# A change to a kernel

A Trainium2 kernel in Tile. Each change is traced through the code before it is run; then its result is given, and at the end why.

## The inputs

From the reference program:

~~~python
D_MODEL = 1024
BATCH = 1
SEQ = 512
DEPTH = 2
CHUNK = 64
Q_BLOCK = 128
HEAD_DIM = 64
ROPE_DIM = HEAD_DIM // 4
ROPE_THETA = 500000.0
RMS_EPS = 1e-6
A_HEADS = D_MODEL // (2 * HEAD_DIM)
A_WIDTH = A_HEADS * HEAD_DIM
B_HEADS = D_MODEL // (4 * HEAD_DIM)
B_QK_WIDTH = B_HEADS * 2 * HEAD_DIM
B_VDIM = 2 * HEAD_DIM
B_WIDTH = B_HEADS * B_VDIM
C_WIDTH = D_MODEL // 2
CONV_W = 3
D_HEADS = D_MODEL // (2 * HEAD_DIM)
D_WIDTH = D_HEADS * HEAD_DIM
D_LEFT_CHUNKS = 8
D_BAND = (D_LEFT_CHUNKS + 1) * CHUNK
REL_CLIP = 128
X_HEADS = 4
X_HEAD_DIM = D_MODEL // X_HEADS
N_MEM = 256
D_FF = 2816
N_EVEN = (DEPTH + 1) // 2
N_ODD = DEPTH // 2
EVEN_SIZES = (A_WIDTH, A_WIDTH, A_WIDTH, A_HEADS, B_QK_WIDTH, B_QK_WIDTH, B_WIDTH)
ODD_SIZES = (C_WIDTH, C_WIDTH, C_WIDTH, D_WIDTH, D_WIDTH, D_WIDTH)
EVEN_IN = 3 * A_WIDTH + A_HEADS + 2 * B_QK_WIDTH + B_WIDTH
ODD_IN = 3 * C_WIDTH + 3 * D_WIDTH
EVEN_MIX = A_WIDTH + B_WIDTH
ODD_MIX = C_WIDTH + D_WIDTH
def setup_inputs(seed: int = 0) -> dict:
    key = jax.random.key(seed)
    ks = jax.random.split(key, 24)
    f32 = jnp.float32
    def dense(k, shape):
        return jax.random.normal(k, shape, f32) * shape[-2] ** -0.5
    def gain(k, shape):
        return 1.0 + 0.05 * jax.random.normal(k, shape, f32)
    x = jax.random.normal(ks[0], (BATCH, SEQ, D_MODEL), f32)
    mem = jax.random.normal(ks[1], (BATCH, N_MEM, D_MODEL), f32)
    offset = jax.random.randint(ks[2], (BATCH, 1), 0, MAX_POS_OFFSET, dtype=jnp.int32)
    positions = offset + jnp.arange(SEQ, dtype=jnp.int32)[None, :]
    return {
        'x': x,
        'mem': mem,
        'positions': positions,
        'ln_gains': gain(ks[3], (DEPTH, 5, D_MODEL)),
        'ffn1_w_in': dense(ks[4], (DEPTH, D_MODEL, 2 * D_FF)),
        'ffn1_w_out': dense(ks[5], (DEPTH, D_FF, D_MODEL)),
        'ffn2_w_in': dense(ks[6], (DEPTH, D_MODEL, 2 * D_FF)),
        'ffn2_w_out': dense(ks[7], (DEPTH, D_FF, D_MODEL)),
        'even_w_in': dense(ks[8], (N_EVEN, D_MODEL, EVEN_IN)),
        'even_f_bias': jax.random.uniform(ks[9], (N_EVEN, A_HEADS), f32, 1.0, 5.0),
        'even_qk_gains': gain(ks[10], (N_EVEN, 4, HEAD_DIM)),
        'even_lambda': 0.1 * jax.random.normal(ks[11], (N_EVEN, 4, HEAD_DIM), f32),
        'even_subln_gain': gain(ks[12], (N_EVEN, B_VDIM)),
        'even_w_out': dense(ks[13], (N_EVEN, EVEN_MIX, D_MODEL)),
        'odd_w_in': dense(ks[14], (N_ODD, D_MODEL, ODD_IN)),
        'odd_conv_w': jax.random.normal(ks[15], (N_ODD, CONV_W, C_WIDTH), f32) * CONV_W ** -0.5,
        'odd_qk_gains': gain(ks[16], (N_ODD, 2, HEAD_DIM)),
        'odd_rel_bias': 0.5 * jax.random.normal(ks[17], (N_ODD, D_HEADS, 2 * REL_CLIP + 1), f32),
        'odd_w_out': dense(ks[18], (N_ODD, ODD_MIX, D_MODEL)),
        'x_w_q': dense(ks[19], (DEPTH, D_MODEL, D_MODEL)),
        'x_w_kv': dense(ks[20], (DEPTH, D_MODEL, 2 * D_MODEL)),
        'x_qk_gains': gain(ks[21], (DEPTH, 2, X_HEAD_DIM)),
        'x_w_o': dense(ks[22], (DEPTH, D_MODEL, D_MODEL)),
    }
def setup_inputs(seed=0):
    import zlib
    import numpy as np
    out = dict(_drawn_inputs(seed))
    spreads = {}
    factors = {'odd_qk_gains': 8.0, 'x_qk_gains': 5.691}
    for name, (base, spread) in spreads.items():
        noise = np.random.default_rng([zlib.crc32(name.encode()), seed]).standard_normal(out[name].shape)
        drawn = base * np.exp(spread * noise) if base else spread * noise
        out[name] = jnp.asarray(drawn.astype(out[name].dtype))
    for name, factor in factors.items():
        out[name] = (out[name] * factor).astype(out[name].dtype)
    return out
~~~

## The kernel

This version passes the check below. Parts that the changes do not touch are left out, as marked.

~~~python
import math
from contextlib import ExitStack
import concourse.bass as bass
import concourse.tile as tile
from concourse import mybir
from concourse._compat import with_exitstack
from concourse.masks import make_identity
F32 = mybir.dt.float32
F32R = mybir.dt.float32r
BF16 = mybir.dt.bfloat16
I32 = mybir.dt.int32
AF = mybir.ActivationFunctionType
# ... lines 13 to 15 left out
DRAM = bass.MemoryType.DRAM
P = 128
D = 1024
KD = D // P
S = 512
NT = S // P
NMEM = 256
# ... lines 23 to 28 stand in the diff
ROPE_DIM = 16
INV_FREQ = (1.0, 0.1939227432012558, 0.03760603070259094, 0.007292664609849453,
            0.0014142135623842478, 0.00027424818836152554, 5.3182957344688475e-05,
# ... lines 32 to 34 left out
TWO_PI_C = 2.0 * math.pi - TWO_PI_A - TWO_PI_B
# ... lines 36 to 39 left out
WMAX = 1024
# ... lines 41 to 44 left out
class Event:
    def __init__(self, n=1):
        self.n = n
    @property
    def on(self):
        return self.n <= 0
    def count(self, k=1):
        self.n -= k
    def set(self):
        self.n = 0
class Token:
    def __init__(self, n):
        self.n = n
    def give(self, k=1):
        self.n += k
class Need:
    def __init__(self, aps=(), tags=()):
        self.aps, self.tags = aps, tags
class Slack:
    def __init__(self, us):
        self.us = us
class Engine:
    def __init__(self, sch, eng, name):
        self.sch, self.eng, self.name = sch, eng, name
    def __getattr__(self, method):
        fn = getattr(self.eng, method)
        sch, name = self.sch, self.name
# ... lines 72 to 82 left out
    def __init__(self, sch, pool, bufs):
        self.sch, self.pool, self.bufs = sch, pool, bufs
    def tile(self, shape, dtype, tag, name, bufs=None):
        return self.sch.tile(self.pool, tag, bufs or self.bufs, shape, dtype, name)
class Sched:
# ... lines 88 to 90 left out
    def __init__(self):
        self.t = {"pe": 0.0, "act": 0.0, "dve": 0.0, "pool": 0.0, "dma": 0.0}
        self.ready, self.used, self.rings, self.free, self.bank = {}, {}, {}, {}, {}
        self.tasks = []
        self.seq = 0
    def keys(self, ap):
        step = ap.ap[0][0]
        off = ap.offset % step if step else ap.offset
        end = off + sum((n - 1) * abs(st) for st, n in ap.ap[1:])
# ... lines 100 to 104 left out
    def tile(self, pool_, tag, bufs, shape, dtype, name):
        t = pool_.tile(shape, dtype, tag=tag, name=name, bufs=bufs)
        ring = self.rings.setdefault(tag, [])
        n = t.tensor.name
        if len(ring) >= bufs:
            self.free[n] = self.used.get(ring.pop(0), 0.0)
        ring.append(n)
        return t
# ... lines 113 to 115 left out
    def price(self, eng, method, outs, ins):
        n = 1
        for st, c in outs[0].ap[1:]:
            n *= c
        m = 1
        for st, c in (ins[0].ap[1:] if ins else ()):
            m *= c
        if eng == "pe":
# ... lines 124 to 130 stand in the diff
            cost = n / 1200.0 + 0.093 * (len(ins) + len(outs) - 1)
            if ins[0].space == PSUM:
                cost -= 0.045
        elif eng == "dve":
            fast = method in ("tensor_scalar", "tensor_copy") and ins[0].space != PSUM
            cost = max(n, m) / (1920.0 if fast else 960.0) + 0.068
            if any(ap.shape[-1] == 1 for ap in ins[1:]):
                cost += 0.06
        elif eng == "pool":
            cost = 0.09 + n * 0.0021 if ins else 0.1 + n * 0.0003
            if method == "tensor_scalar":
                cost = 0.09 + n * 0.004
            if len(ins) > 1 and ins[1].tensor.name.startswith("mhalf"):
                cost = 0.3 + n * 0.164
# ... lines 145 to 159 left out
        end = start + cost
# ... lines 161 to 170 left out
    def add(self, gen, prio):
        self.tasks.append([prio, self.seq, gen, None])
        self.tasks.sort(key=lambda t: t[:2])
        self.seq += 1
# ... lines 175 to 184 left out
        for tag, bufs in w.tags:
            t = max(t, self.tag_free(tag, bufs))
        return t + self.PE_LAG - self.AHEAD
    def run(self):
        while self.tasks:
# ... lines 190 to 197 left out
            else:
                assert first is not None, "every task waits for another"
# ... lines 200 to 208 left out
def tile_trunk(ctx: ExitStack, tc: tile.TileContext, a: dict, out: bass.AP, nsteps: int = 8):
    nc = tc.nc
    sch = Sched()
# ... lines 212 to 214 left out
    sync, swdge = Engine(sch, nc.sync, "dma"), Engine(sch, nc.gpsimd, "swdge")
    cp = ctx.enter_context(tc.tile_pool(name="const", bufs=1))
    wp = Pool(sch, ctx.enter_context(tc.tile_pool(name="wp", bufs=3)), 3)
    sp = ctx.enter_context(tc.tile_pool(name="slots", bufs=9))
    tp = Pool(sch, ctx.enter_context(tc.tile_pool(name="tmp", bufs=2)), 2)
    pm = Pool(sch, ctx.enter_context(tc.tile_pool(name="pm", bufs=3, space=PSUM)), 3)
    psS = Pool(sch, ctx.enter_context(tc.tile_pool(name="ps_s", bufs=2, space=PSUM)), 2)
# ... lines 222 to 224 left out
    def f(t):
        return t.bitcast(F32)
    gains = cp.tile([P, 10 * KD], F32, name="gains")
# ... lines 228 to 233 left out
    nc.scalar.activation(cp.tile([P, 8], F32, name="table"), mhalf, AF.Copy)
    causal = cp.tile([P, P], BF16, name="causal")
    chunked = cp.tile([P, P], BF16, name="chunked")
    def const(name, shape, dtype=F32):
        return cp.tile([P] + list(shape), dtype, name=name)
    e_gcol = const("e_gcol", [4])
    o_gcol, x_gcol, xg2 = const("o_gcol", [2]), const("x_gcol", [8]), const("xg2", [4])
    subln, conv_w, f_bias = const("subln", [1]), const("conv_w", [12]), const("f_bias", [1])
    pos_i, inv = const("pos_i", [NT], I32), const("inv", [8])
# ... lines 243 to 304 stand in the diff
            self.i += 1
            yield self.ready[i]
            return self.parts.pop(i)
        def first(self, j, p):
# ... lines 309 to 316 stand in the diff
            if gcol is None:
                act.activation(hi, src, AF.Copy)
            else:
                act.activation(hi, src, AF.Identity, scale=gcol)
        yield Need([p[0] for p in parts])
        for hi, lo, src, gcol in parts:
            if gcol is None:
# ... lines 324 to 327 left out
    def split(hi, lo, src, gcol=None):
        yield from splits((hi, lo, src, gcol))
# ... lines 330 to 340 left out
        ps = yield from turn_bank("ss")
# ... lines 342 to 349 left out
        ps = yield from turn_bank("rb")
# ... lines 351 to 354 left out
    class Norm:
        def __init__(self, idx, want_row=True, first=False):
            self.first = first
            self.idx = idx
            self.hi, self.lo = [None] * KD, [None] * KD
            self.want_row = want_row
# ... lines 361 to 371 stand in the diff
            yield from split(hi, lo, x[d], gains[:, self.idx * KD + d:self.idx * KD + d + 1])
            self.hi[d], self.lo[d] = hi, lo
            self.fed[d].set()
        def sums(self):
            for d in range(KD):
                yield self.fed[d]
                yield Need([self.lo[d]])
                if d == 0:
                    self.acc = tp.tile([P, S], F32, tag="acc", name="acc", bufs=1)
                    act.activation(self.acc, x[d], AF.Square)
                else:
                    yield tok_sq
                    sq = tp.tile([P, S], F32, tag="sq", name="sq", bufs=3)
# ... lines 385 to 389 left out
        def finish(self):
# ... lines 391 to 394 left out
            self.col_ev.set()
            if self.want_row:
                yield Need([self.col])
                rb = yield from row_bcast(self.col)
                self.row = tp.tile([P, S], F32, tag="rrow", name="rrow", bufs=1)
                act.activation(self.row, rb, AF.Copy)
# ... lines 401 to 411 stand in the diff
        pool_, tag, tok, need = bank
        yield tok
        yield Need((), [need])
        ps = pool_.tile([P, 512], F32, tag=tag, name="ps_m")
        for k in range(KD):
            yield nrm.fed[k]
# ... lines 418 to 424 stand in the diff
        yield tok_s2
        for bank in (BANK_M, BANK_S):
            res.append(bank[0].tile([P, 512], F32, tag=bank[1], name="ps_m"))
        for k in range(KD):
            yield nrm.fed[k]
            c = slice(k * P, (k + 1) * P)
            for j, ps in enumerate(res):
                hi, lo = yield from W.first(j, 2 * k // KD)
                yield Need([nrm.lo[k], lo[:, c]])
                mm3(ps, hi[:, c], lo[:, c], nrm.hi[k], nrm.lo[k], k == 0, k == KD - 1)
        W.give()
        W.give()
    class Tokens:
        def __init__(self, nrm):
            self.nrm = nrm
        def there(self, k):
            yield self.nrm.fed[k]
            yield Need([self.nrm.lo[k]])
# ... lines 443 to 446 left out
    def proj_tok(src, ntt, evac):
        ps = []
        for c in range(2):
            hi, lo = yield from W.get()
            yield Need([hi, lo])
            for t in range(ntt):
                if c == 0 and t % 2 == 0:
                    yield tok_m
                    yield Need((), [M])
                    ps.append(pm.tile([P, 512], F32, tag="m", name="ps_m"))
                o = ps[t // 2][:, (t % 2) * 256:(t % 2 + 1) * 256]
                for kk in range(4):
                    k = 4 * c + kk
                    yield from src.there(k)
                    w = slice(kk * 256, (kk + 1) * 256)
                    mm3(o, src.hi(k, t), src.lo(k, t), hi[:, w], lo[:, w],
                        k == 0 and t % 2 == 0, k == KD - 1 and t % 2 == 1)
# ... lines 464 to 470 stand in the diff
            dve.scalar_tensor_tensor(out=x[d], in0=ps, scalar=scale, in1=x[d],
                                     op0=ALU.mult, op1=ALU.add)
            tok.give()
            if done is not None:
# ... lines 475 to 482 stand in the diff
                left[g] = nd * nk
            hi, lo = ws[g]
            pool_, tag, tok, need = BANK_S if spare and d % 2 else BANK_M
            if i0 == 0:
                yield tok
                yield Need((), [need])
# ... lines 489 to 498 stand in the diff
            if i1 == nk:
                sch.add(evac(ps.pop(d), d, tok), 0)
    def slot(shape, name, dtype=F32R):
# ... lines 502 to 511 stand in the diff
            yield tok_gs
            yield Need([ps, nrm.row])
            gs = tp.tile([P, S], F32, tag="gs", name="gs")
            dve.tensor_tensor(gs, ps, nrm.row, ALU.mult)
            tok_m.give()
            yield Need([gs])
# ... lines 518 to 524 stand in the diff
            us = tp.tile([P, S], F32, tag="us", name="us", bufs=3)
            dve.tensor_tensor(us, ps, nrm.row, ALU.mult)
            tok_s2.give()
            yield pair[0]
            gs = pair[1]
            yield Need([gs])
# ... lines 531 to 559 stand in the diff
            q3 = q.rearrange("p t (h e) -> p (t h) e", e=HD)
            yield Need([sq])
            ss = tp.tile([P, 8], F32, tag="qss", name="qss")
            dve.tensor_reduce(ss, sq.rearrange("p t (h e) -> p (t h) e", e=HD), AX.X, ALU.add)
            tok_sq.give()
# ... lines 565 to 567 left out
            if rope is not None:
                h8 = ROPE_DIM // 2
                t1 = tp.tile([P, 2, 4, ROPE_DIM], F32, tag="rp1", name="rp1", bufs=1)
                t2 = tp.tile([P, 2, 4, ROPE_DIM], F32, tag="rp2", name="rp2", bufs=1)
# ... lines 572 to 596 left out
            q = tp.tile([P, 2, 256], F32, tag="qe", name="qe")
            sq = tp.tile([P, 2, 256], F32, tag="sq", name="qsq", bufs=3)
# ... lines 599 to 616 left out
        done = Event(2 * NT)
# ... lines 618 to 624 left out
                sb = tp.tile([P, 512], F32, tag="gs", name="sb")
# ... lines 626 to 661 left out
        parts = []
        def turn(blocks):
            ps = yield from turn_bank("ps_pt")
            ph = tp.tile([P, 512], F32R, tag="ph", name="ph")
            pl = tp.tile([P, 512], F32R, tag="pl", name="pl")
# ... lines 667 to 686 left out
        yield from turn([(0, t) for t in range(4)])
        yield from turn([(1, t) for t in range(1, 4)])
# ... lines 689 to 701 left out
            r.append((half, tp.tile([P, 1280], F32, tag="P", name="P" + n),
                      tp.tile([P, NT], F32, tag="l", name="l" + n, bufs=4)))
# ... lines 704 to 734 left out
        (_, p1, l1), (_, p0, l0) = heads
# ... lines 736 to 756 left out
        os = tp.tile([P, S], F32, tag="os", name="os", bufs=1)
        sq = tp.tile([P, S], F32, tag="sq", name="osq", bufs=3)
# ... lines 759 to 780 left out
        z = tp.tile([8, S], F32, tag="gs", name="fz")
        b = tp.tile([8, S], F32, tag="us", name="fb", bufs=3)
        m = tp.tile([8, S], F32, tag="sq", name="fm", bufs=3)
# ... lines 784 to 794 left out
        swdge.dma_start(out=cd, in_=b)
        for tok in (tok_gs, tok_us, tok_sq):
# ... lines 797 to 799 left out
    def setup(after):
# ... lines 801 to 804 left out
                           compare_op=ALU.is_ge, fill=BIG)
        pool.memset(chunked, 0.0)
# ... lines 807 to 814 stand in the diff
        swdge.dma_start(out=pos_i, in_=a["positions"])
        swdge.dma_start(out=e_gcol, in_=a["even_gcol"])
        swdge.dma_start(out=e_grow, in_=a["even_grow"].broadcast_to([P, 2, HD]))
        swdge.dma_start(out=o_gcol, in_=a["odd_gcol"])
        swdge.dma_start(out=x_gcol, in_=a["x_gcol"])
        swdge.dma_start(out=subln, in_=a["subln"])
        swdge.dma_start(out=conv_w, in_=a["conv_w"])
        swdge.dma_start(out=f_bias[:8], in_=a["f_bias"])
# ... lines 823 to 826 left out
        act.mul(e_grow[:, 0, :], e_grow[:, 0, :], -0.125)
        pool.memset(e_gcol[0:ROPE_DIM, 2:4], 1.0)
        pool.memset(e_gcol[HD:HD + ROPE_DIM, 2:4], 1.0)
        act.mul(subln, subln, 1.0 - LAMBDA_INIT)
# ... lines 831 to 837 stand in the diff
        dve.tensor_reduce(sm, pr, AX.X, ALU.add)
        act.activation(sm, sm, AF.Exp)
        dve.scalar_tensor_tensor(out=lam, in0=sm[:, 0:1], scalar=LAMBDA_INIT, in1=sm[:, 1:2],
                                 op0=ALU.add, op1=ALU.subtract)
# ... lines 842 to 861 left out
        for i, (cg, sg) in enumerate((rope_q, rope_k)):
            g = e_grow[:, i:i + 1, :]
            pool.tensor_tensor(cg, cos_t, g[:, :, :ROPE_DIM].to_broadcast([P, NT, ROPE_DIM]), ALU.mult)
            pool.tensor_tensor(sg[:, :, :h8], sin_t[:, :, :h8],
# ... lines 866 to 872 stand in the diff
            yield Need([raw])
# ... lines 874 to 880 stand in the diff
        yield Need([acc])
# ... lines 882 to 887 stand in the diff
                                                [[REL_EXT, 4], [-1, P], [1, S]]))
            rel_d.append(bd)
    mem_col = cp.tile([P, 2], F32, name="mem_col")
    mem_ev = Event()
    rel_d = []
    class Unit:
        def __init__(self):
            self.ev = Event(12)
            self.scored = None
            self.end = None
    def project(nrm, u, gq, gk, rope_q=None, rope_k=None, held=None):
# ... lines 899 to 909 left out
    def run_unit(u, heads, n, after, gate=None):
        u.end, u.scored = Event(n), Event(4)
        def go():
# ... lines 913 to 918 left out
            u.ot = slot([2, 2, S], "ot")
# ... lines 920 to 922 left out
            tok_slot.give(2)
            yield u.end
# ... lines 925 to 931 stand in the diff
    def even_plan_end():
        plan_out(a["even_o_b"], 4, 2)
    def even_mixer(nrm, done, early, between):
        tiles = {}
        r = []
        yield from proj_t(nrm, r, m=8)
# ... lines 938 to 943 left out
                    cb = tp.tile([P, S], F32, tag="us", name="cb", bufs=3)
# ... lines 945 to 984 left out
        tiles = {}
# ... lines 986 to 1011 left out
                t = tp.tile([P, S], F32, tag="us", name="conv", bufs=3)
# ... lines 1013 to 1040 left out
        sl, evs = None, {}
# ... lines 1042 to 1084 left out
        sl = slot([2, 2, 2, NMEM], "xkv")
        kv.k, kv.v, kv.ev = sl[:, 0], sl[:, 1], Event(2)
# ... lines 1087 to 1111 left out
            ke = tp.tile([P, 2, 256], F32, tag="qe", name="ke")
            sq = tp.tile([P, 2, 256], F32, tag="sq", name="ksq", bufs=3)
# ... lines 1114 to 1124 left out
        ps = []
# ... lines 1126 to 1151 left out
            sq = tp.tile([P, S], F32, tag="us", name="xsq", bufs=3)
# ... lines 1153 to 1167 left out
            c2 = tp.tile([P, NT], F32, tag="c2", name="c2")
# ... lines 1169 to 1184 left out
        pt = tp.tile([P, 1280], F32, tag="P", name="xP")
        l = tp.tile([P, NT], F32, tag="l", name="xl", bufs=4)
        mn = tp.tile([P, NT], F32, tag="xmn", name="xmn")
        done = Event(NT)
# ... lines 1189 to 1214 left out
        parts = []
# ... lines 1216 to 1222 left out
            ph = tp.tile([P, 512], F32R, tag="ph", name="xph")
            pl = tp.tile([P, 512], F32R, tag="pl", name="xpl")
# ... lines 1225 to 1243 left out
    class Cross:
        def __init__(self, layer):
            self.layer = layer
            self.ahead = (AHEAD0, AHEAD1)[layer]
            self.m = Mem()
            self.m.ev = Event()
# ... lines 1250 to 1256 stand in the diff
        def load(self):
            sch.add(load_mem(self.layer, self.m), 4)
        def begin(self):
            for h in range(self.ahead):
                yield from cross_kv(self.layer, self.m, self.kv[h])
        def plan(self):
# ... lines 1263 to 1269 left out
        def run(self, nrm, done):
            ends, tiles = [], {}
# ... lines 1272 to 1297 left out
    for kind, layer in steps:
# ... lines 1299 to 1303 left out
        elif kind == "cross":
            crosses[layer].plan()
        else:
            ffn_plan(a[f"{kind}_in{layer}"], a[f"{kind}_oa{layer}"], a[f"{kind}_ob{layer}"])
    def store(d):
        sync.dma_start(out=out[d], in_=x[d])
    def spine():
# ... lines 1311 to 1317 stand in the diff
                nxt = Norm(l2 * 5 + NIDX[k2], k2 != "cross")
                done = nxt.feed
            else:
                nxt, done = None, store
            if kind in ("ffn1", "ffn2"):
                yield from ffn(nrm, done)
            elif kind == "mix":
                early, between = crosses[layer].load, crosses[layer].begin()
                if ("cross", layer) not in steps:
                    early, between = (lambda: None), nothing()
# ... lines 1328 to 1331 left out
    with tc.manual_schedule():
        warm = psT.tile([P, 512], F32, tag="t", name="warm")
        for _ in range(WARM):
            nc.tensor.matmul(warm[:, :P], ident, ident, start=True, stop=True)
        W.start()
        sync.dma_start(out=x[0], in_=a["x"][0])
# ... lines 1338 to 1344 stand in the diff
        sch.add(spine(), 5)
        sch.run()
# ... lines 1347 to 1405 left out
def kernel(**inputs):
# ... lines 1407 to 1411 left out
    for name, v in arrays.items():
        aps[name] = nc.dram_tensor(name, v.shape, mybir.dt.from_np(v.dtype), kind="ExternalInput").ap()
# ... lines 1414 to 1418 left out
~~~

## The check

Each version is built for the chip and then run in the instruction-level simulator with its race detector on. The run must end, and the outputs must be finite and agree with the reference within bounds. A version can fail by a data race, a semaphore race, a deadlock, NaN or inf, wrong values, a read of memory that it has not written, or a refusal by the build. The simulator fills memory that was never written with NaN and refuses most reads of bytes that still belong to an earlier tile. Tile gives a tile its slot at its first write; tiles of one tag take their slots in the order in which the code first writes them, while other ready work may be reordered; a deadlock over slots is found when the kernel is built.

## Change 1, to the kernel above

~~~diff
--- before.py
+++ after.py
@@ -23,6 +23,8 @@
 DFF = 2816
 NF = DFF // P
 PARTS = ((0, 7), (7, 14), (14, 22))
+FILL = 3
+HS = S // 2
 HD = 64
 EPS = 1e-6
 BIG = 1e30
@@ -124,7 +126,7 @@
             if method == "transpose":
                 cost = 0.108
             elif ins[0].dtype == F32R:
-                cost = n / 2400.0 if n >= 256 else 0.213
+                cost = (n + 32) / 2400.0 if n >= 256 else 0.213
             else:
                 cost = 0.06
         elif eng == "act":
@@ -243,62 +245,134 @@
     rope_q = const("cos_q", [NT, ROPE_DIM]), const("sin_q", [NT, ROPE_DIM])
     rope_k = const("cos_k", [NT, ROPE_DIM]), const("sin_k", [NT, ROPE_DIM])
     lam = const("lam", [1])
-    def mm(ps, l, r, start, stop):
-        pe.matmul(ps, l, r, start=start, stop=stop)
-    def mm3(ps, ah, al, bh, bl, start, stop):
-        mm(ps, ah, bh, start, False)
-        mm(ps, ah, bl, False, False)
-        mm(ps, al, bh, False, stop)
+    def mm(ps, l, r, start, stop, go_on=False):
+        pe.matmul(ps, l, r, start=start, stop=stop, skip_group_check=go_on)
+    def mm3(ps, ah, al, bh, bl, start, stop, go_on=False):
+        mm(ps, ah, bh, start, False, go_on)
+        mm(ps, ah, bl, False, False, go_on)
+        mm(ps, al, bh, False, stop, go_on)
     def transpose(dst, src):
         pe.transpose(dst, src, ident)
     tok_m, tok_s2, tok_t, tok_o = Token(3), Token(2), Token(2), Token(1)
     tok_us, tok_gs, tok_sq, tok_os = Token(3), Token(2), Token(3), Token(1)
     tok_q, tok_p, tok_pair = Token(2), Token(2), Token(1)
     tok_slot = Token(9)
+    tok_a22, tok_sum = Token(2), Token(2)
+    class Source:
+        def __init__(self, tok, uses=1):
+            self.tok, self.left = tok, uses
+            self.ap, self.ev = None, Event()
+        def there(self, ap):
+            self.ap = ap
+            self.ev.set()
+        def used(self):
+            self.left -= 1
+            if self.left == 0:
+                self.tok.give()
+    class Chunk(Source):
+        def __init__(self, src, n, uses=1):
+            super().__init__(W.tok_raw, uses)
+            self.src, self.n = src, n
+        def load(self, piece=0, pieces=1):
+            if piece == 0:
+                self.there(wp.tile([P, WMAX], F32, tag="raw", name="raw", bufs=3))
+            w = slice(self.n * piece // pieces, self.n * (piece + 1) // pieces)
+            sync.dma_start(out=self.ap[:, w], in_=self.src[:, w])
+    class Sums:
+        def __init__(self, w1, w2):
+            self.a1 = Chunk(w1, WMAX, 3)
+            self.a22, self.s31 = Source(tok_a22), Source(tok_p, 2)
+            self.s2, self.s4 = Source(tok_os, 2), Source(tok_sum)
+            self.w1, self.w2 = w1, w2
+        def loads(self):
+            h = WMAX // 2
+            yield tok_p
+            t = tp.tile([P, WMAX], F32, tag="P", name="s31")
+            t2 = t.rearrange("p (a c) -> p a c", a=2)
+            gap = self.w2.offset + h - self.w1.offset
+            sync.dma_start(out=t2, in_=bass.AP(self.w1.tensor, self.w1.offset,
+                                               [list(self.w1.ap[0]), [gap, 2], [1, h]]))
+            sch.add(self.acc(t, t2), 2)
+            yield W.tok_raw
+            self.a1.load()
+            yield tok_a22
+            u = tp.tile([P, h], F32, tag="ph", name="a22")
+            sync.dma_start(out=u, in_=self.w2[:, h:])
+            self.a22.there(u)
+            sch.add(self.add(), 2)
+        def acc(self, t, t2):
+            yield Need([t])
+            a21 = self.w2[:, :WMAX // 2].unsqueeze(1).to_broadcast([P, 2, WMAX // 2])
+            swdge.dma_start(out=t2, in_=a21, accum_op=ALU.add)
+            self.s31.there(t)
+        def add(self):
+            h = WMAX // 2
+            yield self.s31.ev
+            yield tok_os
+            a1, t = self.a1.ap, self.s31.ap
+            yield Need([a1, t])
+            s2 = tp.tile([P, h], F32, tag="os", name="s2", bufs=1)
+            pool.tensor_tensor(s2, t[:, h:], a1[:, :h], ALU.add)
+            self.s31.used()
+            self.a1.used()
+            self.s2.there(s2)
+            yield tok_sum
+            s4 = tp.tile([P, h], F32, tag="pl", name="s4")
+            pool.tensor_tensor(s4, s2, a1[:, h:], ALU.add)
+            self.s2.used()
+            self.a1.used()
+            self.s4.there(s4)
     class Weights:
         def __init__(self):
-            self.plan, self.raw, self.parts = [], {}, {}
-            self.tok_raw, self.tok_w = Token(3), Token(3)
+            self.loads, self.ops = [], []
+            self.parts = {}
+            self.tok_raw, self.tok_w = Token(3), Token(6)
             self.i = 0
+        def chunk(self, src, n):
+            c = Chunk(src, n)
+            self.loads.append(c)
+            self.ops.append(c)
         def start(self):
-            self.loaded = [Event() for _ in self.plan]
-            self.ready = [Event() for _ in self.plan]
+            self.ready = [Event() for _ in self.ops]
             self.half = [[Event(), Event()] for _ in range(2)]
-        def load(self, j, piece=0, pieces=1):
-            src, n = self.plan[j]
-            if piece == 0:
-                self.raw[j] = wp.tile([P, WMAX], F32, tag="raw", name="raw")
-                self.loaded[j].set()
-            w = slice(n * piece // pieces, n * (piece + 1) // pieces)
-            sync.dma_start(out=self.raw[j][:, w], in_=src[:, w])
         def loader(self):
-            for j in range(len(self.plan)):
-                yield self.tok_raw
-                if j not in self.raw:
-                    self.load(j)
+            for c in self.loads:
+                if isinstance(c, Sums):
+                    yield from c.loads()
+                else:
+                    yield self.tok_raw
+                    if c.ap is None:
+                        c.load()
+        def tile(self):
+            return wp.tile([P, WMAX], F32R, tag="w", name="w", bufs=6)
         def splitter(self):
             order = [(j, p, 2) for p in range(2) for j in range(2)]
-            for j, p, pieces in order + [(j, 0, 1) for j in range(2, len(self.plan))]:
-                n = self.plan[j][1]
+            for j, p, pieces in order + [(j, 0, 1) for j in range(2, len(self.ops))]:
+                op = self.ops[j]
+                yield op.ev
+                n = op.n if isinstance(op, Chunk) else op.ap.shape[-1]
                 if p == 0:
-                    yield self.loaded[j]
                     yield self.tok_w
-                    self.parts[j] = (wp.tile([P, WMAX], F32R, tag="wh", name="wh"),
-                                     wp.tile([P, WMAX], F32R, tag="wl", name="wl"))
+                    if n > WMAX // 2:
+                        yield self.tok_w
+                        self.parts[j] = (self.tile(), self.tile())
+                    else:
+                        w = self.tile().rearrange("p (a c) -> p a c", a=2)
+                        self.parts[j] = (w[:, 0, :], w[:, 1, :])
                 if j >= self.i + 2:
                     yield Slack(SLACK_W)
-                raw, (hi, lo) = self.raw[j], self.parts[j]
+                raw, (hi, lo) = op.ap, self.parts[j]
                 w = slice(n * p // pieces, n * (p + 1) // pieces)
                 yield Need([raw[:, w]])
                 act.activation(hi[:, w], raw[:, w], AF.Copy)
-                sch.add(self.low(j, raw, hi, lo, w, p == pieces - 1), 2)
-        def low(self, j, raw, hi, lo, w, last):
+                sch.add(self.low(j, op, hi, lo, w, p == pieces - 1), 2)
+        def low(self, j, op, hi, lo, w, last):
             yield Need([hi[:, w]])
-            dve.tensor_tensor(lo[:, w], raw[:, w], f(hi[:, w]), ALU.subtract)
+            dve.tensor_tensor(lo[:, w], op.ap[:, w], f(hi[:, w]), ALU.subtract)
             if j < 2:
                 self.half[j][last].set()
             if last:
-                self.tok_raw.give()
+                op.used()
                 self.ready[j].set()
         def get(self):
             i = self.i
@@ -309,8 +383,8 @@
             self.i = 2
             yield self.half[j][p]
             return self.parts[j]
-        def give(self):
-            self.tok_w.give()
+        def give(self, n=2):
+            self.tok_w.give(n)
     W = Weights()
     def splits(*parts):
         for hi, lo, src, gcol in parts:
@@ -361,11 +435,52 @@
             self.fed = [Event() for _ in range(KD)]
             self.acc = None
             self.col_ev, self.row_ev = Event(), Event()
-        def feed(self, d):
-            sch.add(self.part(d), 0)
+            self.bs, self.bev = [], [Event() for _ in range(4)]
+        def feed(self, d, free=None):
+            sch.add(self.part(d, free), 0)
             if d == 0:
                 sch.add(self.sums(), 0)
-        def part(self, d):
+        B11, T3, B21, B22, NT1, NT2, T4 = range(7)
+        def operand(self, op, kk):
+            i = 7 * kk + op
+            return self.bs[i // 4][:, i % 4, 0, :], self.bs[i // 4][:, i % 4, 1, :]
+        def seven(self):
+            yield self.row_ev
+            yield tok_slot
+            t = slot([8, HS], "hn", F32)
+            for kk in range(4):
+                i0 = 7 * kk
+                runs, i = [], i0
+                while i < i0 + 7:
+                    if i % 4 == 0:
+                        yield tok_slot
+                        self.bs.append(slot([4, 2, HS], "bop"))
+                    e = min(i - i % 4 + 4, i0 + 7)
+                    runs.append((self.bs[i // 4][:, i % 4:i % 4 + e - i], t[:, i - i0:e - i0, :]))
+                    i = e
+                yield Need([x[kk], x[kk + 4], self.row])
+                for j in range(2):
+                    d = kk + 4 * j
+                    dve.scalar_tensor_tensor(
+                        out=t[:, 2 * j:2 * j + 2, :].rearrange("p a c -> p (a c)"), in0=x[d],
+                        scalar=gains[:, self.idx * KD + d:self.idx * KD + d + 1], in1=self.row,
+                        op0=ALU.mult, op1=ALU.mult)
+                dve.tensor_tensor(t[:, self.NT1], t[:, self.B11], t[:, 1], ALU.subtract)
+                dve.tensor_tensor(t[:, self.T3], t[:, self.B22], t[:, 1], ALU.subtract)
+                for o, u, v in ((self.NT2, self.T3, self.B11), (self.T4, self.NT2, self.B21)):
+                    dve.scalar_tensor_tensor(out=t[:, o], in0=t[:, u], scalar=-1.0, in1=t[:, v],
+                                             op0=ALU.mult, op1=ALU.subtract)
+                yield Need([t])
+                for r, src in runs:
+                    act.activation(r[:, :, 0, :], src, AF.Copy)
+                yield Need([r[:, :, 0, :] for r, _ in runs])
+                for r, src in runs:
+                    dve.tensor_tensor(r[:, :, 1, :], src, f(r[:, :, 0, :]), ALU.subtract)
+                self.bev[kk].set()
+            tok_slot.give()
+        def part(self, d, free=None):
+            if free is not None:
+                yield free
             hi = cp.tile([P, S], F32R, tag=f"xh{d}", name=f"xh{d}")
             lo = cp.tile([P, S], F32R, tag=f"xl{d}", name=f"xl{d}")
             yield Need([x[d]])
@@ -401,11 +516,13 @@
                 tok_t.give()
                 self.row_ev.set()
     def plan_t(src):
-        W.plan.append((src, WMAX))
+        W.chunk(src, WMAX)
     def plan_tok(src):
-        W.plan += [(src[0], WMAX), (src[1], WMAX)]
+        for c in range(2):
+            W.chunk(src[c], WMAX)
     def plan_out(src, nk, nd):
-        W.plan += [(src[g], nd * nk * P) for g in range(KD // nd)]
+        for g in range(KD // nd):
+            W.chunk(src[g], nd * nk * P)
     BANK_M, BANK_S = (pm, "m", tok_m, M), (psS, "s", tok_s2, SC)
     def proj_t(nrm, res, bank=BANK_M, m=P):
         hi, lo = yield from W.get()
@@ -418,7 +535,7 @@
             c = slice(k * m, (k + 1) * m)
             yield Need([nrm.lo[k], lo[:, c]])
             mm3(ps[:m], hi[:, c], lo[:, c], nrm.hi[k], nrm.lo[k], k == 0, k == KD - 1)
-        W.give()
+        W.give(2 if m == P else 1)
         res.append(ps)
     def pair_t(nrm, res):
         yield tok_m
@@ -464,7 +581,7 @@
                 if c == 1 and t % 2 == 1:
                     sch.add(evac(t // 2, ps[t // 2].rearrange("p (t c) -> p t c", t=2)), 1)
             W.give()
-    def out_proj(kts, nd, tiles, scale, done=None, spare=False):
+    def out_proj(kts, nd, tiles, scale, done=None, spare=False, between=(), read=None):
         nk = len(kts)
         def evac(ps, d, tok):
             yield Need([ps])
@@ -475,8 +592,15 @@
                 done(d)
         ws, left, ps = {}, {}, {}
         order = [(0, 0, nk - 1), (1, 0, nk - 1), (0, nk - 1, nk), (1, nk - 1, nk)]
+        if between:
+            order[:1] = [(0, 0, nk // 2), None, (0, nk // 2, nk - 1)]
         order += [(d, 0, nk) for d in range(2, KD)]
-        for d, i0, i1 in order:
+        for o in order:
+            if o is None:
+                for step in between:
+                    yield from step
+                continue
+            d, i0, i1 = o
             g, dd = d // nd, d % nd
             if g not in ws:
                 ws[g] = yield from W.get()
@@ -489,10 +613,12 @@
                 ps[d] = pool_.tile([P, 512], F32, tag=tag, name="ps_o")
             for i in range(i0, i1):
                 c = slice((dd * nk + i) * P, (dd * nk + i + 1) * P)
-                th, tl, ev = tiles[kts[i]]
-                yield ev
+                yield tiles[kts[i]][2]
+                th, tl, _ = tiles[kts[i]]
                 yield Need([tl, lo[:, c]])
                 mm3(ps[d], hi[:, c], lo[:, c], th, tl, i == 0, i == nk - 1)
+                if read is not None:
+                    read(d, i)
             left[g] -= i1 - i0
             if left[g] == 0:
                 W.give()
@@ -502,10 +628,142 @@
         return sp.tile([P] + list(shape), dtype, tag="S", name=name)
     def ffn_plan(w_in, w_oa, w_ob):
         for pi, (j0, j1) in enumerate(PARTS):
+            last = None
             for j in range(j0, j1):
-                plan_t(w_in[j])
-                plan_t(w_in[NF + j])
-            plan_out(w_oa[pi * KD:(pi + 1) * KD] if pi < 2 else w_ob, j1 - j0, 1)
+                if j < FILL:
+                    plan_t(w_in[j])
+                    plan_t(w_in[NF + j])
+                    continue
+                g = Sums(w_in[j], w_in[NF + j])
+                W.loads.append(g)
+                W.ops += [g.a1] + ([last.a22] if last else []) + [g.s2]
+                W.ops += ([last.s4] if last else []) + [g.s31]
+                last = g
+            out_ = w_oa[pi * KD:(pi + 1) * KD] if pi < 2 else w_ob
+            n = (j1 - j0) * P
+            W.chunk(out_[0], n)
+            W.ops += [last.a22, last.s4]
+            for d in range(1, KD):
+                W.chunk(out_[d], n)
+    class Pair:
+        def __init__(self, nrm, res):
+            self.nrm, self.res = nrm, res
+            self.e1, self.e2, self.e3, self.e22 = Event(), Event(), Event(), Event()
+        def product(self, ps, w, op, start):
+            for kk in range(4):
+                yield self.nrm.bev[kk]
+                c = slice(kk * P, (kk + 1) * P)
+                bh, bl = self.nrm.operand(op, kk)
+                yield Need([bl, w[1][:, c]])
+                mm3(ps[:, :HS], w[0][:, c], w[1][:, c], bh, bl, start and kk == 0, kk == 3, not start)
+        @staticmethod
+        def bank(b):
+            pool_, tag, tok, need = b
+            yield tok
+            yield Need((), [need])
+            return pool_.tile([P, 512], F32, tag=tag, name="ps_m")
+        def p1_p2(self):
+            h = WMAX // 2
+            hi, lo = yield from W.get()
+            self.b1 = yield from self.bank(BANK_M)
+            yield from self.product(self.b1, (hi[:, :h], lo[:, :h]), Norm.B11, True)
+            sch.add(self.c1(), 0)
+            b3 = yield from self.bank(BANK_M)
+            yield from self.product(b3, (hi[:, h:], lo[:, h:]), Norm.B21, True)
+            W.give()
+            sch.add(self.c11(b3), 1)
+        def p6(self):
+            w = yield from W.get()
+            yield self.e1
+            yield Need([self.u[:, :HS]])
+            yield from self.product(self.b1, w, Norm.NT2, False)
+            W.give(1)
+            sch.add(self.c2(), 0)
+        def p5_p7(self):
+            h = WMAX // 2
+            hi, lo = yield from W.get()
+            self.b2 = yield from self.bank(BANK_S)
+            yield from self.product(self.b2, (hi[:, h:], lo[:, h:]), Norm.NT1, True)
+            sch.add(self.n22(), 0)
+            yield self.e2
+            yield Need([self.u[:, HS:]])
+            yield from self.product(self.b1, (hi[:, :h], lo[:, :h]), Norm.T3, False)
+            W.give()
+            sch.add(self.c3(), 0)
+        def p4(self):
+            w = yield from W.get()
+            yield self.e3
+            yield Need([self.v[:, :HS]])
+            yield from self.product(self.b1, w, Norm.T4, False)
+            W.give(1)
+        def p3(self):
+            w = yield from W.get()
+            yield self.e22
+            yield Need([self.v[:, HS:]])
+            yield from self.product(self.b2, w, Norm.B22, False)
+            W.give(1)
+            sch.add(self.end(), 1)
+        def c1(self):
+            yield tok_us
+            self.u = tp.tile([P, S], F32, tag="us", name="u", bufs=3)
+            yield Need([self.b1])
+            act.activation(self.u[:, :HS], self.b1[:, :HS], AF.Copy)
+            self.e1.set()
+        def c2(self):
+            yield Need([self.b1])
+            act.activation(self.u[:, HS:], self.b1[:, :HS], AF.Copy)
+            self.e2.set()
+        def c3(self):
+            yield tok_sq
+            self.v = tp.tile([P, S], F32, tag="sq", name="v_", bufs=3)
+            yield Need([self.b1])
+            act.activation(self.v[:, :HS], self.b1[:, :HS], AF.Copy)
+            self.e3.set()
+        def c11(self, b3):
+            yield tok_gs
+            self.g = tp.tile([P, S], F32, tag="gs", name="g")
+            yield self.e1
+            yield Need([b3, self.u[:, :HS]])
+            dve.tensor_tensor(self.g[:, :HS], b3[:, :HS], self.u[:, :HS], ALU.add)
+            tok_m.give()
+        def n22(self):
+            yield self.e3
+            yield Need([self.b2, self.v[:, :HS]])
+            dve.tensor_tensor(self.v[:, HS:], self.b2[:, :HS], self.v[:, :HS], ALU.add)
+            self.e22.set()
+        def end(self):
+            g = self.g
+            yield Need([self.b2, self.u[:, HS:]])
+            dve.tensor_tensor(g[:, HS:], self.b2[:, :HS], self.u[:, HS:], ALU.add)
+            tok_s2.give()
+            tok_us.give()
+            yield Need([g])
+            act.activation(g, g, AF.Silu)
+            yield Need([g, self.b1])
+            dve.scalar_tensor_tensor(out=g[:, :HS], in0=self.b1[:, :HS], scalar=-1.0, in1=g[:, :HS],
+                                     op0=ALU.mult, op1=ALU.mult)
+            tok_m.give()
+            dve.scalar_tensor_tensor(out=g[:, HS:], in0=self.v[:, HS:], scalar=-1.0, in1=g[:, HS:],
+                                     op0=ALU.mult, op1=ALU.mult)
+            tok_sq.give()
+            yield Need([g])
+            gh, gl = self.res()
+            yield from split(gh, gl, g)
+            tok_gs.give()
+            self.res.ev.set()
+    class Gated:
+        def __init__(self, tiles, j, where):
+            self.tiles, self.j, self.where = tiles, j, where
+            self.ev = Event()
+            tiles[j] = (None, None, self.ev)
+        def __call__(self):
+            if isinstance(self.where, int):
+                hi, lo = (cp.tile([P, S], F32R, tag=f"x{c}{self.where}", name=f"g{c}{self.where}")
+                          for c in "hl")
+            else:
+                hi, lo = self.where[:, 0, :], self.where[:, 1, :]
+            self.tiles[self.j] = (hi, lo, self.ev)
+            return hi, lo
     def ffn(nrm, done):
         def gate(pair, ps):
             yield nrm.row_ev
@@ -518,7 +776,7 @@
             act.activation(gs, gs, AF.Silu)
             pair.append(gs)
             pair[0].set()
-        def up(pair, ps, gh, gl, ev):
+        def up(pair, ps, res):
             yield nrm.row_ev
             yield tok_us
             yield Need([ps, nrm.row])
@@ -531,29 +789,60 @@
             dve.tensor_tensor(gs, gs, us, ALU.mult)
             tok_us.give()
             yield Need([gs])
+            gh, gl = res()
             yield from split(gh, gl, gs)
             tok_gs.give()
-            ev.set()
+            res.ev.set()
+        sch.add(nrm.seven(), 3)
         for pi, (j0, j1) in enumerate(PARTS):
-            gated = {}
-            ns = 0
+            gated, ns, last = {}, 0, None
             for j in range(j0, j1):
-                if (j - j0) % 2 == 0:
-                    yield tok_slot
-                    ns += 1
-                    sl = slot([2, 2, S], "gated")
-                gh, gl = sl[:, (j - j0) % 2, 0, :], sl[:, (j - j0) % 2, 1, :]
-                r, pair = [], [Event()]
-                gated[j] = (gh, gl, Event())
-                if nrm.first and j == 0:
-                    yield from pair_t(nrm, r)
-                    sch.add(gate(pair, r[0]), 1)
+                if pi == 0 and j >= FILL - 1:
+                    where = j - FILL + 1
+                elif pi == 1:
+                    where = j - j0
+                elif pi == 2 and j < j0 + 4:
+                    where = j - j0 + 4
                 else:
-                    yield from proj_t(nrm, r)
-                    sch.add(gate(pair, r[0]), 1)
-                    yield from proj_t(nrm, r, BANK_S)
-                sch.add(up(pair, r[1], *gated[j]), 1)
-            yield from out_proj(list(range(j0, j1)), 1, gated, 0.5, done if pi == 2 else None, True)
+                    i = j - j0 - 4 * (pi == 2)
+                    if i % 2 == 0:
+                        yield tok_slot
+                        ns += 1
+                        sl = slot([2, 2, S], "gated")
+                    where = sl[:, i % 2]
+                res = Gated(gated, j, where)
+                if j < FILL:
+                    r, pair = [], [Event()]
+                    if nrm.first and j == 0:
+                        yield from pair_t(nrm, r)
+                        sch.add(gate(pair, r[0]), 1)
+                    else:
+                        yield from proj_t(nrm, r)
+                        sch.add(gate(pair, r[0]), 1)
+                        yield from proj_t(nrm, r, BANK_S)
+                    sch.add(up(pair, r[1], res), 1)
+                    continue
+                g = Pair(nrm, res)
+                yield from g.p1_p2()
+                if last:
+                    yield from last.p4()
+                yield from g.p6()
+                if last:
+                    yield from last.p3()
+                yield from g.p5_p7()
+                last = g
+            if pi < 2:
+                done_, read = None, None
+            else:
+                tok_slot.give(7)
+                free = {d: Event() for d in range(4, KD)}
+                def done_(d):
+                    done(d, free[d]) if d in free and done is not store else done(d)
+                def read(d, i):
+                    if d == KD - 1 and i < 4:
+                        free[i + 4].set()
+            yield from out_proj(list(range(j0, j1)), 1, gated, 0.5, done_, True,
+                                (last.p4(), last.p3()), read)
             tok_slot.give(ns)
     def qk_tile(nrm, dst, ev, gcol=None, rope=None):
         def chain(i, q, sq):
@@ -807,8 +1096,10 @@
         pool.memset(chunked[0:HD, HD:P], BIG)
         for i, w in enumerate(INV_FREQ):
             pool.memset(inv[:, i:i + 1], w)
-        lamp = tp.tile([P, 4, HD], F32, tag="ph", name="lamp")
-        e_grow = tp.tile([P, 2, HD], F32, tag="pl", name="e_grow")
+        yield tok_slot
+        st = slot([8, 256], "setup", F32)
+        lamp = st[:, 0].rearrange("p (a e) -> p a e", e=HD)
+        e_grow = st[:, 1, :P].rearrange("p (a e) -> p a e", e=HD)
         cos_t = tp.tile([P, NT, ROPE_DIM], F32, tag="memr", name="cos_t")
         sin_t = tp.tile([P, NT, ROPE_DIM], F32, tag="memr", name="sin_t")
         swdge.dma_start(out=lamp, in_=a["lam"].broadcast_to([P, 4, HD]))
@@ -831,7 +1122,7 @@
         xv = x_gcol.rearrange("p (l q t) -> p l q t", l=2, q=2)
         dve.scalar_tensor_tensor(out=xg2.rearrange("p (l t) -> p l t", l=2), in0=xv[:, :, 0, :],
                                  scalar=-0.0625, in1=xv[:, :, 1, :], op0=ALU.mult, op1=ALU.mult)
-        pr = tp.tile([P, 2, HD], F32, tag="qe", name="lpr")
+        pr = st[:, 1, P:].rearrange("p (a e) -> p a e", e=HD)
         lv = lamp.rearrange("p (a b) e -> p a b e", b=2)
         dve.tensor_tensor(pr, lv[:, :, 0, :], lv[:, :, 1, :], ALU.mult)
         sm = tp.tile([P, 2], F32, tag="lsm", name="lsm", bufs=1)
@@ -866,7 +1157,7 @@
                                g[:, :, h8:ROPE_DIM].to_broadcast([P, NT, h8]), ALU.mult)
             pool.tensor_tensor(sg[:, :, h8:], sin_t[:, :, h8:],
                                g[:, :, :h8].to_broadcast([P, NT, h8]), ALU.mult)
-        acc = tp.tile([P, NMEM], F32, tag="P", name="macc")
+        acc = st[:, 2]
         for d in range(KD):
             raw = tp.tile([P, NMEM], F32, tag="memr", name="mem0")
             swdge.dma_start(out=raw, in_=a["mem"][:, d, :])
@@ -874,7 +1165,7 @@
             if d == 0:
                 act.activation(acc, raw, AF.Square)
             else:
-                sq = tp.tile([P, NMEM], F32, tag="qe", name="macs")
+                sq = st[:, 3 + d % 2]
                 act.activation(sq, raw, AF.Square)
                 yield Need([sq])
                 pool.tensor_tensor(acc, acc, sq, ALU.add)
@@ -882,6 +1173,7 @@
         ss = yield from token_sums(acc)
         rstd(mem_col, ss, 1.0 / D)
         mem_ev.set()
+        tok_slot.give()
         for u in range(2):
             bd = dp.tile([4, P, S], F32, name=f"rel_d{u}")
             swdge.dma_start(out=bd, in_=bass.AP(a["rel"].tensor, a["rel"].offset + 4 * u * REL_EXT + P - 1,
@@ -925,7 +1217,7 @@
             tok_slot.give(1)
         sch.add(go(), 1)
     def even_plan():
-        W.plan.append((a["even_wf"], KD * 8))
+        W.chunk(a["even_wf"], KD * 8)
         for i in range(12):
             plan_tok(a["even_w"][i])
         plan_out(a["even_o_a"], 4, 2)
@@ -1250,7 +1542,8 @@
             self.kv = [Mem() for _ in range(4)]
             self.q = [Mem() for _ in range(4)]
         def plan_kv(self, h):
-            W.plan += [(a["x_kv"][self.layer * 4 + h, c], WMAX) for c in range(4)]
+            for c in range(4):
+                W.chunk(a["x_kv"][self.layer * 4 + h, c], WMAX)
         def plan_begin(self):
             for h in range(self.ahead):
                 self.plan_kv(h)
@@ -1311,7 +1604,7 @@
         nrm = Norm(NIDX["ffn1"], first=True)
         for d in range(KD):
             nrm.feed(d)
-        sch.add(setup(nrm.row_ev), 4)
+        sch.add(setup(nrm.bev[3]), 4)
         for i, (kind, layer) in enumerate(steps):
             if i + 1 < len(steps):
                 k2, l2 = steps[i + 1]
@@ -1338,7 +1631,7 @@
         sync.dma_start(out=gains, in_=a["ln_gains"])
         for d in range(1, KD):
             if d <= 4:
-                W.load((d - 1) % 2, (d - 1) // 2, 2)
+                W.ops[(d - 1) % 2].load((d - 1) // 2, 2)
             sync.dma_start(out=x[d], in_=a["x"][d])
         sch.add(W.loader(), 1)
         sch.add(W.splitter(), 2)
~~~

### Trace

1. Inventory, in diff order.
- Constants `FILL=3`, `HS=256`; a pricing term.
- `mm`/`mm3` gain `go_on`, which becomes `skip_group_check`.
- New tokens `tok_a22(2)`, `tok_sum(2)`; classes `Source`, `Chunk`, `Sums` (tags raw, P, ph, os, pl).
- Weights: tags wh and wl (3 each) become one tag w (6).
- `Norm.seven`: 8 S slots. `part` takes a `free` event.
- Plans use `W.chunk`; `proj_t` gives 2 or 1.
- `out_proj`: `between`, `read`.
- `ffn_plan`, `Pair`, `Gated` and `ffn` are rewritten; banks m and s, tags us, sq, gs, xh/xl.
- `setup` uses one S slot and waits on `bev[3]`.

2. Space. wh+wl were 2·3·4096 B = 24576 B; w is 6·4096 B = 24576 B. `s31` is 4096 B in tag P of 5120 B. `a22`, `s4`, `s2` are 2048 B, as wide as the [P,512] tiles of ph, pl and os. The slots `[4,2,256]`, `[8,256]` and `[2,2,512]` all hold 2048 words. No growth.

3. Are the operand blocks right? `t[:,0..3]` receives B11, B12, B21, B22. NT1 = B11−B12 is formed before index 1 is overwritten by T3 = B22−B12. NT2 = −T3−B11 and T4 = −NT2−B21 = T3+B11−B21. That is Winograd's set, with NT1 and NT2 negated.

4. Weight sums. Let G1,G2 be the gate halves and U1,U2 the up halves. The DMA with `gap = w2.offset + h - w1.offset` loads G1 and U2; `accum_op=ALU.add` adds U1 to both: G1+U1 and U1+U2. `s2` = U1+U2+G1; `s4` = s2+G2. With A11=−G1 and A12=−G2 these are −S3, S1, S2, −S4.

5. Products. b1 = G1·B11 = −P1. b3 = G2·B21, so `g[:,:HS]` = b3+u is the gate, left columns. b1 += S2·NT2 gives −U2, copied to `u[:,HS:]`. b2 = S1·NT1 = −P5. b1 += (−S3)·T3 gives −U3, copied to v. `n22`: v right = −P5−U3 = −C22. p4 makes b1 = −U3+P4 = −C21. p3 makes b2 = −P5−P3, and adding `u[:,HS:]` gives −C12, which is the gate, right columns. `end` multiplies b1 and v by −1, yielding up. The signs all agree.

6. Do the reopened groups accumulate? After p1, `start and kk == 0` is false, so no bit clear occurs. The PSUM page says a matmul without `first_mm` adds where the bit is set; p1 set it for those 256 columns, and two live tiles never share a bank. The intermediate reads are placed by events: `yield self.e1` before p6, `e2` before p7, `e3` before p4, `e22` before p3. Each event is set after its copy is issued, so Tile sees read then write.

7. Consumption order. ops per pair: a1, last.a22, s2, last.s4, s31. `ffn` calls p1_p2, last.p4, p6, last.p3, p5_p7. Identical. At the part's end: out0, a22, s4, out1; `out_proj` gets out0 at (0,0,nk//2), runs p4 and p3, then gets out1. Identical.

8. Could `tok_w(6)` block? out0 holds 2, a22 and s4 one each, out1 two: exactly 6, and a22/s4 give anyway before out1 is read. `even_wf` has n=64, takes one tile, and `W.give(2 if m == P else 1)` returns one.

9. Token cycle among sums? s2 of pair g waits `tok_os`, returned when g−1's s2 is split and its s4 formed. That s4 needs one of two `tok_sum`; when the splitter stands at g.s2 it has passed (g−2).s4, so one is back. s31 of g+2 waits for g.s31, split next. a1's third use is s4, reached as above. No cycle.

10. ph, pl, P and os are shared with attention, and `turn` prints no `tok_a22`. Can a `Sums` load come while attention runs? Before the first `Sums` stand six fill chunks. All six loaded with three raw tokens means three are split, needing all 6 w tiles, so every earlier weight chunk has been given back. Attention before that output projection is emitted. Going the other way, the last a22 and s4 are split before out1. This closes on the chunk count.

11. Banks. Pair g+1 takes two m banks while b1(g) is held: 3 of 3; b3(g) has been returned by `c11`, b1(g−1) by `end`. The s banks: b2(g) is released after p3(g), before b2(g+2) is needed. At the part's end: b1(last), perhaps b3(last), one output bank: 3. `end` reads `self.g`, set by `c11` as soon as `tok_gs` comes; the last pair finds at most one other gs holder.

12. Slots. `seven` takes 1+7 (operands 0..27, four per slot; kk=3 covers 21..27 in slots 5 and 6). Fill j=0,1 takes 1: total 9. hn returns, and setup takes it. Part 2 needs 2 beside 7, so it needs setup finished or its slot returned; setup ends with `tok_slot.give()` and waits on no later part. `tok_slot.give(7)` precedes the last p4/p3, whose reads of bop are not yet issued. Who could take a slot between? The next mixer or ffn runs in the same spine after `out_proj`; setup could only if it had starved since part 0, although hn came free for it there. Closes.

13. xh/xl reuse. Gated j=2 writes xh0 from `up`, added after both of j=2's projections are issued. j=3..6 use 1..4. Part 1 uses 0..6 after part 0's `out_proj`; part 2 uses 4..7. The next norm writes 0..3 freely and 4..7 only after `free[i+4].set()`, fired at d=7 after the matmul reading tile i. No earlier reader is missed.

14. Does `seven` read x before part 0 adds to it? Products wait on `bev[3]`, set after the last x read, and the spine reaches `out_proj` later. Ordered.

15. Setup. lamp, e_grow, pr, acc and the two sq blocks are disjoint 256-word rows (pr is the second half of row 1). All are written before being read, and `give` follows `token_sums(acc)`.

16. Legality. The accumulating DMA is issued on gpsimd, which the Trainium skill's DMA page requires; it has one source dtype and unique destinations, and `yield Need([t])` with Tile's dependency orders it after the load. GpSimd adds touch only SBUF. `scalar_tensor_tensor` has one PSUM input. The F32R operands that the change adds are written as F32R by ACT or DVE.

17. Weighing. No certain fault appears. The riskiest access is the early return of seven slots; the sequential spine closes it. The residue is Winograd rounding against an unseen bound, though hi/lo splitting keeps it small, and how unseen wrapper lines take `accum_op`. The forecast is a pass.

Verdict before the run: it passes the check (chance of passing: 77 in 100).

### Result

The version passed the check. It also gave the right result on a Trainium2 chip.

## Why change 1 passed

A near version deadlocked:

~~~text
DeadlockException: Deadlock detected!
Tile w_9831 (needed by I-9832, InstActivation from kernel.py::75) is waiting for a slot of tag 'w' (without tag= or offset=, a tile's tag is its name) of pool 'wp' (bufs=6); all of that tag's slots are held by w_9745, w_9746, w_9776, w_9777, w_9811, w_9813.
Tile s31_9885 (needed by I-9886, InstDMACopy from kernel.py::75) is waiting for a slot of tag 'P' of pool 'tmp' (bufs=2); all of that tag's slots are held by s31_9630, s31_9757.
Tile s4_9845 (needed by I-9846, InstTensorTensor from kernel.py::75) is waiting for a slot of tag 'pl' of pool 'tmp' (bufs=2); all of that tag's slots are held by s4_9661, s4_9731.
[cut]
~~~

From that version to this one:

~~~diff
--- before.py
+++ after.py
@@ -246,10 +246,10 @@
     rope_k = const("cos_k", [NT, ROPE_DIM]), const("sin_k", [NT, ROPE_DIM])
     lam = const("lam", [1])
-    def mm(ps, l, r, start, stop):
-        pe.matmul(ps, l, r, start=start, stop=stop)
-    def mm3(ps, ah, al, bh, bl, start, stop):
-        mm(ps, ah, bh, start, False)
-        mm(ps, ah, bl, False, False)
-        mm(ps, al, bh, False, stop)
+    def mm(ps, l, r, start, stop, go_on=False):
+        pe.matmul(ps, l, r, start=start, stop=stop, skip_group_check=go_on)
+    def mm3(ps, ah, al, bh, bl, start, stop, go_on=False):
+        mm(ps, ah, bh, start, False, go_on)
+        mm(ps, ah, bl, False, False, go_on)
+        mm(ps, al, bh, False, stop, go_on)
     def transpose(dst, src):
         pe.transpose(dst, src, ident)
@@ -536,5 +536,5 @@
             yield Need([nrm.lo[k], lo[:, c]])
             mm3(ps[:m], hi[:, c], lo[:, c], nrm.hi[k], nrm.lo[k], k == 0, k == KD - 1)
-        W.give()
+        W.give(2 if m == P else 1)
         res.append(ps)
     def pair_t(nrm, res):
@@ -656,5 +656,5 @@
                 bh, bl = self.nrm.operand(op, kk)
                 yield Need([bl, w[1][:, c]])
-                mm3(ps[:, :HS], w[0][:, c], w[1][:, c], bh, bl, start and kk == 0, kk == 3)
+                mm3(ps[:, :HS], w[0][:, c], w[1][:, c], bh, bl, start and kk == 0, kk == 3, not start)
         @staticmethod
         def bank(b):
~~~

The easiest place to break was the weight pool's accounting. `self.tok_w` starts at 6, matching `bufs=6` of tag `w`. The splitter takes two tokens for a wide operand but one when `n > WMAX // 2` is false. `W.chunk(a["even_wf"], KD * 8)` has n = 64, so it takes one. Its consumer is `yield from proj_t(nrm, r, m=8)`, and `W.give(2 if m == P else 1)` returns exactly that one.

In the near version that call reached plain `W.give()`, whose default is now `n=2`. After the even mixer, seven tokens stood for six slots. While every operand takes two, the odd token lies idle; the FFN's one-tile operands can spend it. The message fits: `w_9831` waits while six tiles hold the tag, two adjacent pairs and two singles. With six true tokens the splitter would have stopped at `yield self.tok_w`. Instead the seventh tile's first write was emitted ahead of the reads that free a slot. The waits for `s31_9885` and `s4_9845` are likely consequences.

The rule comes from the code and the message: tokens returned must equal slots taken, since written order decides who gets a slot. The build stopped there, so nothing reached a chip in that version. The passing version ran right on the chip.

The trace in hindsight. The forecast was right. Step 8 decided it: it counted six tokens at a part's end (2 + 1 + 1 + 2) and matched `even_wf`'s one tile with `W.give(2 if m == P else 1)`, the very line the near version lacks. Steps 9 and 10 closed the other token loops; step 10 rests on that true six-token count.

The result settles step 17's doubts: the rounding stays within the check's bound, and `accum_op` passes the unseen wrapper lines. Step 10 rested partly on attention lines left out. Step 12 assumed, without unseen lines, that no other task takes a slot after `tok_slot.give(7)`.

To carry over. When a change makes operands of one pool take a varying number of slots, match every token return, its default argument included, with what the splitter took for that operand, the narrow special case first.
